# A change to a kernel

A Trainium2 kernel in raw Bass. Each change is traced through the code before it is run; then its result is given, and at the end why.

## The inputs

From the reference program:

~~~python
D_MODEL = 1024
BATCH = 1
SEQ = 256
DEPTH = 2
CHUNK = 64
HEAD_DIM = 64
MIX_WIDTH = D_MODEL
A_WIDTH = 3 * MIX_WIDTH // 8
B_WIDTH = 3 * MIX_WIDTH // 8
LRU_WIDTH = MIX_WIDTH - A_WIDTH - B_WIDTH
A_HEADS = A_WIDTH // HEAD_DIM
A_KV_HEADS = 2
A_GROUP = A_HEADS // A_KV_HEADS
B_HEADS = B_WIDTH // HEAD_DIM
WINDOW = 128
WINDOW_CHUNKS = WINDOW // CHUNK
B_LEFT_CHUNKS = 8
B_BAND = (B_LEFT_CHUNKS + 1) * CHUNK
REL_CLIP = 256
LRU_BLOCKS = 4
LRU_BLOCK_W = LRU_WIDTH // LRU_BLOCKS
CONV_WIDTH = 4
LRU_C = 8.0
ROT_DIM = HEAD_DIM // 4
ROPE_THETA = 500000.0
N_MEM = 256
CROSS_HEADS = 4
CROSS_HEAD_DIM = D_MODEL // CROSS_HEADS
D_FF = ((8 * D_MODEL // 3 + 127) // 128) * 128
EPS = 1e-6
NEG_INF = -1e30
MIX_SIZES = [A_WIDTH, A_KV_HEADS * HEAD_DIM, A_KV_HEADS * HEAD_DIM,
             B_WIDTH, B_WIDTH, B_WIDTH,
             LRU_WIDTH, LRU_WIDTH]
MIX_IN = sum(MIX_SIZES)
MIX_SPLITS = [int(v) for v in np.cumsum(MIX_SIZES)[:-1]]
~~~

The reference program's inputs, by name, type and shape:

~~~text
x: float32 [1, 256, 1024]
mem: float32 [1, 256, 1024]
ffn1_norm: float32 [2, 1024]
ffn1_w_in: float32 [2, 1024, 5632]
ffn1_w_out: float32 [2, 2816, 1024]
mix_norm: float32 [2, 1024]
w_in: float32 [2, 1024, 2304]
attn_sinks: float32 [2, 6]
rel_bias: float32 [2, 6, 513]
conv_w: float32 [2, 4, 256]
conv_b: float32 [2, 256]
rg_a_w: float32 [2, 4, 64, 64]
rg_a_b: float32 [2, 256]
rg_x_w: float32 [2, 4, 64, 64]
rg_x_b: float32 [2, 256]
lru_lambda: float32 [2, 256]
group_norm: float32 [2, 1024]
w_out: float32 [2, 1024, 1024]
cross_norm: float32 [2, 1024]
mem_norm: float32 [2, 1024]
w_cq: float32 [2, 1024, 1024]
w_ckv: float32 [2, 1024, 2048]
w_co: float32 [2, 1024, 1024]
ffn2_norm: float32 [2, 1024]
ffn2_w_in: float32 [2, 1024, 5632]
ffn2_w_out: float32 [2, 2816, 1024]
final_norm: float32 [1024]
~~~

## The kernel

This version passes the check below. Parts that the changes do not touch are left out, as marked.

~~~python
from contextlib import ExitStack
import numpy as np
import concourse.bass as bass
from concourse import mybir
F32 = mybir.dt.float32
F32R = mybir.dt.float32r
ALU = mybir.AluOpType
ACT = mybir.ActivationFunctionType
AX_X = mybir.AxisListType.X
P = 128
D = 1024
SEQ = 256
DEPTH = 2
TT = SEQ // P
KD = D // P
CHUNK = 64
HD = 64
# ... lines 18 to 25 left out
D_FF = 2816
# ... lines 27 to 31 left out
SLOTS = 3
FFN_STEPS = D_FF // 256
FFN_UNITS = 3 * FFN_STEPS
U_FFN1 = 0
U_CK = [33, 43, 44, 45]
U_V = 34
# ... lines 38 to 40 left out
U_CV = [46, 52]
U_WOUT = 48
U_CQ = 54
U_CO = 58
U_FFN2 = 62
# ... lines 46 to 48 left out
SMALL = S_RG + 4 * P
C_ID, C_FLIP, C_ROT, C_COS, C_SIN, C_MASK = 0, 128, 256, 384, 640, 896
CONSTS = C_MASK + 256
ACC = [0, 1, 2, 3]
GU = [4, 5]
# ... lines 54 to 64 stand in the diff
def slot_of(pos):
    return pos % SLOTS
def prior_unit(pos):
    if pos >= SLOTS:
# ... lines 69 to 75 stand in the diff
        def sem(name):
            return ctx.enter_context(nc.semaphore(name))
# ... lines 78 to 80 left out
        resid = sb("resid", [P, TT, D])
        xn = sb("xn", [P, TT, D])
        pair = sb("pair", [P, KD, 2 * SEQ], F32R)
        gain_row = sb("gain_row", [P, 2, D])
        mem_pair = sb("mem_pair", [P, KD, 2 * SEQ], F32R)
# ... lines 86 to 94 left out
        consts = sb("consts", [P, CONSTS])
        small = sb("small", [P, SMALL])
# ... lines 97 to 101 left out
        neg_max = sb("neg_max", [P, TT, N_HEADS])
        denom = sb("denom", [P, TT, N_HEADS])
        sink_exp = sb("sink_exp", [P, TT, A_HEADS])
        sp = sb("sp", [P, 32])
        ps = ctx.enter_context(nc.psum_tensor("ps", [P, 8, 512], F32))
        silu = ffn_tmp[:, 0:512].rearrange("p (t n) -> p t n", t=2)
        hid = ffn_tmp[:, 512:1024].rearrange("p (t n) -> p t n", t=2)
        conv_in = ffn_tmp[:, 0:518].rearrange("p (c n) -> p c n", c=LT)
        conv_out = ffn_tmp[:, 518:1030].rearrange("p (c n) -> p c n", c=LT)
        conv_in_flat = ffn_tmp[:, 0:512]
# ... lines 112 to 114 left out
        lru = cv[:, :, :].rearrange("p t (a n) -> p (t a) n", a=2)
        qk_a_raw = mix[:, 0:1024].rearrange("p (j n) -> p j n", j=4)
        qk_a = mix[:, 1024:2048].rearrange("p (j n) -> p j n", j=4)
        qk_b = mix[:, 2048:3584].rearrange("p (j n) -> p j n", j=6)
        v_ab = mix[:, 3584:4608].rearrange("p (t n) -> p t n", t=TT)
        cq = mix[:, 0:2048].rearrange("p (k n) -> p k n", k=KD)
        hankel = mix[:, 0:1536].rearrange("p (g n) -> p g n", g=B_HEADS)
        ident = consts[:, C_ID:C_ID + P]
        flip = consts[:, C_FLIP:C_FLIP + P]
        rot_t = consts[:, C_ROT:C_ROT + P]
# ... lines 125 to 132 stand in the diff
        hi_ready, lo_ready, unit_used = sem("hi_ready"), sem("lo_ready"), sem("unit_used")
        small_landed = sem("small_landed")
        squares_ready, rstd_ready, xn_ready = sem("squares_ready"), sem("rstd_ready"), sem("xn_ready")
        xn_turned, pair_hi_ready, pair_lo_ready = sem("xn_turned"), sem("pair_hi_ready"), sem("pair_lo_ready")
        gate_up_ready, silu_ready, hid_ready = sem("gate_up_ready"), sem("silu_ready"), sem("hid_ready")
        hid_turned, hid_hi_ready, hid_lo_ready = sem("hid_turned"), sem("hid_hi_ready"), sem("hid_lo_ready")
        acc_ready, resid_ready = sem("acc_ready"), sem("resid_ready")
        kv_kept = sem("kv_kept")
        proj_kept, xr_kept = sem("proj_kept"), sem("xr_kept")
        conv_ready, gates_ready, gates_exp_ready = sem("conv_ready"), sem("gates_ready"), sem("gates_exp_ready")
        sig_ready, decay_ready, gain2_ready, root_ready = (
            sem("sig_ready"), sem("decay_ready"), sem("gain2_ready"), sem("root_ready"))
        cube_ready, gelu_tanh_ready, y_lru_ready, y_lru_turned = (
            sem("cube_ready"), sem("gelu_tanh_ready"), sem("y_lru_ready"), sem("y_lru_turned"))
        lam_ready, lam_exp_ready, decay_scale_ready = sem("lam_ready"), sem("lam_exp_ready"), sem("decay_scale_ready")
        rope_turned, rope_ready = sem("rope_turned"), sem("rope_ready")
        scores_ready, max_ready, probs_ready = sem("scores_ready"), sem("max_ready"), sem("probs_ready")
        probs_turned, probs_t_kept = sem("probs_turned"), sem("probs_t_kept")
        y_kept, cq_kept = sem("y_kept"), sem("cq_kept")
        y_ready, sink_ready, sink_exp_ready = sem("y_ready"), sem("sink_ready"), sem("sink_exp_ready")
# ... lines 153 to 165 stand in the diff
                sp_eng.dma_start(
                    raw[:, s, :],
# ... lines 168 to 182 stand in the diff
            sp_eng.wait_ge(stored, 16 * TT)
        @block.gpsimd
        def _(pool):
# ... lines 186 to 188 left out
            def roots(before, t, width, signal):
                cols = rstd[:, t, 0:width]
# ... lines 191 to 202 left out
        def _(act):
            def after_unit(layer, pos, turn=0):
                act.wait_ge(unit_used, layer * UNITS + turn * SLOTS + pos + 1 + CREDIT)
            def split_hi(layer, pos, turn=0):
                s = slot_of(pos)
                act.wait_ge(raw_landed[s], (layer * SLOT_USES[s] + turn + pos // SLOTS + 1) * 16)
                act.wait_ge(unit_used, layer * UNITS + turn * SLOTS + prior_unit(pos) + 1 + CREDIT)
                nc.scalar.activation(w_hi[:, s, :], raw[:, s, :], ACT.Copy).then_inc(hi_ready, 1)
            def squares(layer, n, t, source):
# ... lines 212 to 221 stand in the diff
                    nc.scalar.activation(target[:, 4 * b:4 * b + 4, t * P:(t + 1) * P],
                                         ps[:, banks[2 * t + b], :].rearrange("p (k n) -> p k n", k=4),
                                         ACT.Copy).then_inc(pair_hi_ready, 1)
            def load_gains(layer, n):
                act.dma_start(gain_row[:, n % 2, :],
                              gains_dram[bass.ds(layer * N_NORM + n, 1), :].rearrange("a d -> (a d)").partition_broadcast(P))\
                   .then_inc(gain_row_landed[n % 2], 16)
# ... lines 229 to 259 left out
            def copy(out_ap, in_ap, signal):
                nc.scalar.activation(out_ap, in_ap, ACT.Copy).then_inc(signal, 1)
# ... lines 262 to 286 left out
            def keep_probs_t(layer, i):
                n = 384 if i < 12 else 512
                act.wait_ge(probs_turned, layer * N_HEADS + i + 1)
                copy(probs_t[:, i % 2, 0:n], ps[:, TP[i % 2], 0:n], probs_t_kept)
            def o_hi(layer, h):
# ... lines 292 to 313 stand in the diff
                    squares(layer, MEM, t, y)
                load_gains(layer, MIX)
                def first_step_extras():
# ... lines 317 to 333 stand in the diff
                    copy(out_ap, src.rearrange("p (c n) -> p c n", c=2) if shape else src, proj_kept)
# ... lines 335 to 356 left out
                def lru_decay():
                    act.wait_ge(sig_ready, layer + 1)
                    for c in range(LT):
                        for j, func in ((2, ACT.Exp), (3, ACT.Tanh)):
                            ins = nc.scalar.activation(lru[:, j, c * SEQ:(c + 1) * SEQ], lru[:, 0, c * SEQ:(c + 1) * SEQ],
                                                       func, scale=sp[:, 18 + c:19 + c])
                    ins.then_inc(decay_ready, 1)
                def lru_root():
# ... lines 365 to 446 stand in the diff
            for t in range(TT):
                act.wait_ge(resid_ready, DEPTH * N_RESID + t + 1)
                nc.scalar.activation(xn[:, t, :], resid[:, t, :], ACT.Square, scale=D ** -0.5,
                                     accum_out=sums[:, t, 0:1]).then_inc(last_squares, 1)
        @block.vector
        def _(dve):
            steps = [0]
            def step(ins):
                ins.then_inc(dve_step, 1)
                steps[0] += 1
            def after_step(layer):
                dve.wait_ge(dve_step, layer * N_DVE + steps[0])
            def after_unit(layer, pos, turn=0):
                dve.wait_ge(unit_used, layer * UNITS + turn * SLOTS + pos + 1 + CREDIT)
            def split_lo(layer, pos, turn=0):
                s = slot_of(pos)
                dve.wait_ge(hi_ready, layer * UNITS + turn * SLOTS + pos + 1)
                nc.vector.tensor_tensor(w_lo[:, s, :], raw[:, s, :], w_hi[:, s, :].bitcast(F32),
                                        ALU.subtract).then_inc(lo_ready, 1)
            def scale_rows(layer, n, t, source=resid, target=xn):
# ... lines 467 to 469 left out
                for g, (lo_, hi_) in enumerate(GROUPS if n == GROUP else ((0, D),)):
                    ins = nc.vector.scalar_tensor_tensor(out=target[:, t, lo_:hi_], in0=source[:, t, lo_:hi_],
# ... lines 472 to 474 left out
            def keep_low(layer, n, t, target=pair, banks=XB):
                for b in range(2):
                    dve.wait_ge(pair_hi_ready, (layer * N_NORM + n) * 4 + 2 * t + b + 1)
                    nc.vector.tensor_tensor(target[:, 4 * b:4 * b + 4, SEQ + t * P:SEQ + (t + 1) * P],
                                            ps[:, banks[2 * t + b], :].rearrange("p (k n) -> p k n", k=4),
                                            target[:, 4 * b:4 * b + 4, t * P:(t + 1) * P].bitcast(F32),
                                            ALU.subtract).then_inc(pair_lo_ready, 1)
# ... lines 482 to 499 stand in the diff
                    nc.vector.tensor_tensor(hid[:, t, :], silu[:, t, :], ps[:, GU[t], 256:512],
                                            ALU.mult).then_inc(hid_ready, 1)
            def hid_lo(layer, f, it):
                dve.wait_ge(hid_hi_ready, layer * N_HT + f * FFN_STEPS + it + 1)
                nc.vector.tensor_tensor(hid_pair[:, :, SEQ:2 * SEQ], ps[:, TP[0], :].rearrange("p (k n) -> p k n", k=2),
                                        hid_pair[:, :, 0:SEQ].bitcast(F32), ALU.subtract).then_inc(hid_lo_ready, 1)
# ... lines 506 to 578 left out
            def keep_y(layer, g):
                dve.wait_ge(y_ready, 2 * layer + g + 1)
                for t in range(TT):
                    scale = denom[:, t, 6 * g:6 * g + 6].unsqueeze(2).to_broadcast([P, 6, HD])
                    ins = nc.vector.tensor_tensor(
                        y[:, t, g * 384:(g + 1) * 384].rearrange("p (h d) -> p h d", h=6),
                        ps[:, ACC[t], 0:384].rearrange("p (h d) -> p h d", h=6), scale, ALU.mult)
# ... lines 586 to 599 stand in the diff
                def first_step_extras():
# ... lines 601 to 619 stand in the diff
                after_unit(layer, U_XR)
# ... lines 621 to 624 left out
                for j in range(4):
                    for c in range(LT):
# ... lines 627 to 631 left out
                        ins = nc.vector.scalar_tensor_tensor(out=conv_out[:, c, :], in0=conv_in[:, c, j:j + SEQ], scalar=w,
# ... lines 633 to 644 left out
                after_step(layer)
# ... lines 646 to 667 stand in the diff
                    square = conv_in_flat
                    step(nc.vector.tensor_tensor(square, lru[:, 2, :], lru[:, 2, :], ALU.mult))
# ... lines 670 to 676 stand in the diff
                    step(nc.vector.scalar_tensor_tensor(out=gelu, in0=gelu, scalar=1.0, in1=gate, op0=ALU.add, op1=ALU.mult))
                def lru_scan():
# ... lines 679 to 682 left out
                    for c in range(LT):
                        cols = slice(c * SEQ, (c + 1) * SEQ)
# ... lines 685 to 687 left out
                    nc.vector.scalar_tensor_tensor(out=xn[:, 1, 0:512], in0=gelu, scalar=0.5, in1=lru[:, 0, :],
                                                   op0=ALU.mult, op1=ALU.mult).then_inc(y_lru_ready, 1)
                for i in range(12 + 1):
                    if i < 12:
# ... lines 692 to 740 stand in the diff
                keep_low(layer, CROSS, 0)
# ... lines 742 to 745 left out
                def head_max(i):
                    dve.wait_ge(scores_ready, layer * N_HEADS + i + 1)
                    step(nc.vector.reduce_max(row_max[:, :, i], ps[:, GU[i % 2], :].rearrange("p (t n) -> p t n", t=2), AX_X))
                    after_step(layer)
                    nc.vector.tensor_scalar(neg_max[:, :, i], row_max[:, :, i], -1.0 / 16, None, ALU.mult).then_inc(max_ready, 1)
                def scale_probs(i):
                    dve.wait_ge(probs_ready, layer * N_HEADS + i + 1)
                    step(nc.vector.reciprocal(denom[:, :, i], denom[:, :, i]))
                    after_step(layer)
                    for t in range(TT):
                        cols = probs[:, i % 2, t * 256:(t + 1) * 256]
                        ins = nc.vector.tensor_scalar(cols, cols, denom[:, t, i:i + 1], None, ALU.mult)
                    ins.then_inc(probs_scaled, 1)
                def o_lo(h):
                    dve.wait_ge(o_hi_ready, layer * CROSS_HEADS + h + 1)
                    nc.vector.tensor_tensor(pair[:, 2 * h:2 * h + 2, SEQ:2 * SEQ],
# ... lines 762 to 803 stand in the diff
                        p = pos + half
# ... lines 805 to 807 left out
                        if norm is not None:
# ... lines 809 to 814 stand in the diff
                            k = 4 * half + kk
# ... lines 816 to 842 left out
            def accumulate(layer, pos, source, k0, first, last, turn=0):
                for t in range(TT):
                    accumulate_tile(layer, pos, source, k0, t, first, last, turn)
# ... lines 846 to 859 left out
            def feature_major(layer, pos, source, bank):
                for c in range(2):
                    feature_half(layer, pos, source, bank, c)
            def turn_rows(layer, n, t, source=xn, banks=XB):
                pe.wait_ge(xn_ready, (layer * N_NORM + n) * TT + t + 1)
                for b in range(2):
                    for kk in range(4):
                        k = 4 * b + kk
                        ins = nc.tensor.transpose(ps[:, banks[2 * t + b], kk * P:(kk + 1) * P],
                                                  source[:, t, k * P:(k + 1) * P], ident)
                    ins.then_inc(xn_turned, 1)
            def pair_ready(layer, n, t, b):
# ... lines 872 to 877 stand in the diff
                nc.tensor.matmul(ps[:, TP[1], :], flip, hankel[:, 2 * j:2 * j + 2, :].rearrange("p g n -> p (g n)"),
# ... lines 879 to 886 left out
            def ffn(layer, f, first, norm):
# ... lines 888 to 913 left out
                hidden_ready(FFN_STEPS - 1)
# ... lines 915 to 932 stand in the diff
                feature_major(layer, U_AQK[1], pair, ACC[3])
# ... lines 934 to 1013 left out
                for i in range(12 + 2):
# ... lines 1015 to 1026 left out
                        ins.then_inc(y_lru_turned, 1)
                    if i >= 2:
# ... lines 1029 to 1058 stand in the diff
                    if h >= 2:
                        pe.wait_ge(probs_ready, layer * N_HEADS + i - 1)
# ... lines 1061 to 1065 left out
                def weigh_cross(h):
                    b = h % 2
                    pe.wait_ge(probs_t_kept, layer * N_HEADS + 12 + h + 1)
                    for c in range(2):
                        for r in range(TT):
                            f = slice(h * 256 + c * P, h * 256 + (c + 1) * P)
# ... lines 1072 to 1102 stand in the diff
def _token_columns(w):
    return w.reshape(2, 4, P, 512).transpose(0, 2, 1, 3).reshape(2, P, UNIT)
def _rows(w):
    return w.reshape(-1, 2, P, D).transpose(0, 2, 1, 3).reshape(-1, P, UNIT)
def _ffn_units(w_in, w_out):
    cols = [_token_columns(np.concatenate([w_in[:, 256 * i:256 * i + 256], w_in[:, D_FF + 256 * i:D_FF + 256 * i + 256]], 1))
# ... lines 1109 to 1120 left out
    qk_b = np.concatenate([q_b, k_b], 1)
# ... lines 1122 to 1163 left out
def kernel(**inputs):
# ... lines 1165 to 1167 left out
    arrays = {
        "x": a["x"], "mem": a["mem"],
# ... lines 1170 to 1178 stand in the diff
    args = [nc.dram_tensor(f"in_{n}", v.shape, F32, kind="ExternalInput").ap() for n, v in arrays.items()]
# ... lines 1180 to 1183 left out
~~~

## The check

Each version is built for the chip and then run in the instruction-level simulator with its race detector on. The run must end, and the outputs must be finite and agree with the reference within bounds. A version can fail by a data race, a semaphore race, a deadlock, NaN or inf, wrong values, a read of memory that it has not written, or a refusal by the build. The simulator fills memory that was never written with NaN and refuses most reads of bytes that still belong to an earlier tile.

## Change 1, to the kernel above

~~~diff
--- before.py
+++ after.py
@@ -54,11 +54,12 @@
 TP = [6, 7]
 XB = GU + TP
 A_ORDER = [0, 3, 1, 4, 2, 5]
-KV_BANK = [TP[1], ACC[3], ACC[2], ACC[3], ACC[2], ACC[3], ACC[0], ACC[1]]
+KV_BANK = [ACC[0], ACC[3], ACC[2], ACC[3], ACC[2], ACC[3], ACC[0], ACC[1]]
 FFN1, MEM, MIX, GROUP, CROSS, FFN2 = range(6)
 N_NORM, N_RESID, N_GU, N_HT, N_KV, N_PROJ, N_HEADS, N_Y = 6, 8, 4 * FFN_STEPS, 2 * FFN_STEPS, 8, 8, 16, 4
+CQ_BANK = [ACC[2], ACC[3], ACC[0], ACC[1]]
 GROUPS = ((0, 384), (384, 768), (768, 1024))
-N_DVE = 96
+N_DVE = 100
 CREDIT = 3
 def col(i):
     return A_ORDER[i] if i < A_HEADS else i
@@ -69,7 +70,7 @@
         return pos - SLOTS
     last = max(q for q in range(UNITS) if q % SLOTS == pos % SLOTS)
     return last - UNITS
-def trunk_kernel(nc, x, mem, stream, small_dram, gains_dram, rel_dram, final_gain, consts_dram, out):
+def trunk_kernel(nc, x, mem, stream, small_dram, gains_dram, rel_dram, consts_dram, out):
     with ExitStack() as ctx:
         def sb(name, shape, dt=F32):
             return ctx.enter_context(nc.sbuf_tensor(name, shape, dt))
@@ -125,8 +126,9 @@
         cos = consts[:, C_COS:C_COS + SEQ]
         sin = consts[:, C_SIN:C_SIN + SEQ]
         window_mask = consts[:, C_MASK:C_MASK + 256]
-        consts_landed, x_landed, mem_landed, hankel_landed = (
-            sem("consts_landed"), sem("x_landed"), sem("mem_landed"), sem("hankel_landed"))
+        ident_landed, consts_landed, mem_landed, hankel_landed = (
+            sem("ident_landed"), sem("consts_landed"), sem("mem_landed"), sem("hankel_landed"))
+        x_landed = [sem("x_landed0"), sem("x_landed1")]
         gain_row_landed = [sem("gain_row_landed0"), sem("gain_row_landed1")]
         flip_ready, bias_kept, root_consts_ready = sem("flip_ready"), sem("bias_kept"), sem("root_consts_ready")
         raw_landed = [sem(f"raw_landed{s}") for s in range(SLOTS)]
@@ -153,13 +155,13 @@
         probs_scaled, o_ready, o_hi_ready, o_lo_ready = (
             sem("probs_scaled"), sem("o_ready"), sem("o_hi_ready"), sem("o_lo_ready"))
         dve_step, pool_step, act_step = sem("dve_step"), sem("pool_step"), sem("act_step")
-        last_squares, last_rstd, result_ready, gain_landed, stored = (
-            sem("last_squares"), sem("last_rstd"), sem("result_ready"), sem("gain_landed"), sem("stored"))
+        last_squares, last_rstd, result_ready, stored = (
+            sem("last_squares"), sem("last_rstd"), sem("result_ready"), sem("stored"))
         block = ctx.enter_context(nc.Block())
         @block.sync
         def _(sp_eng):
-            sp_eng.dma_start(resid[:, :, :], x.rearrange("b (t p) d -> p (b t) d", p=P)).then_inc(x_landed, 16)
-            sp_eng.dma_start(consts[:, :], consts_dram).then_inc(consts_landed, 16)
+            sp_eng.dma_start(resid[:, 0, :], x[0, 0:P, :]).then_inc(x_landed[0], 16)
+            sp_eng.dma_start(consts[:, 0:P], consts_dram[:, 0:P]).then_inc(ident_landed, 16)
             def load_unit(layer, pos, turn=0):
                 s = slot_of(pos)
                 sp_eng.wait_ge(lo_ready, layer * UNITS + turn * SLOTS + prior_unit(pos) + 1 + CREDIT)
@@ -168,15 +170,14 @@
                     stream[bass.ds(layer * UNITS + turn * SLOTS + pos, 1), :, :].rearrange("a p n -> p (a n)"),
                 ).then_inc(raw_landed[s], 16)
             with sp_eng.Fori(0, DEPTH) as layer:
-                for pos in range(SLOTS):
-                    load_unit(layer, pos)
+                load_unit(layer, 0)
+                load_unit(layer, 1)
+                load_unit(layer, 2)
                 with sp_eng.Fori(0, UNITS // SLOTS - 1) as turn:
                     for s in range(SLOTS):
                         load_unit(layer, SLOTS + s, turn)
                 for pos in range(UNITS // SLOTS * SLOTS, UNITS):
                     load_unit(layer, pos)
-            sp_eng.wait_ge(xn_ready, ((DEPTH - 1) * N_NORM + GROUP + 1) * TT)
-            sp_eng.dma_start(y[:, 0, :], final_gain.partition_broadcast(P)).then_inc(gain_landed, 16)
             for t in range(TT):
                 sp_eng.wait_ge(result_ready, t + 1)
                 sp_eng.dma_start(out[0, t * P:(t + 1) * P, :], xn[:, t, :]).then_inc(stored, 16)
@@ -212,10 +213,9 @@
                 ins = nc.scalar.activation(xn[:, t, :], source[:, t, :], ACT.Square, scale=D ** -0.5,
                                            accum_out=sums[:, t, 0:1])
                 ins.then_inc(squares_ready, 1)
-            def residual_squares(layer, n, use):
-                for t in range(TT):
-                    act.wait_ge(resid_ready, layer * N_RESID + 2 * use + t + 1)
-                    squares(layer, n, t, resid)
+            def residual_squares(layer, n, use, t):
+                act.wait_ge(resid_ready, layer * N_RESID + 2 * use + t + 1)
+                squares(layer, n, t, resid)
             def keep_high(layer, n, t, target=pair, banks=XB):
                 for b in range(2):
                     act.wait_ge(xn_turned, (layer * N_NORM + n) * 4 + 2 * t + b + 1)
@@ -292,22 +292,25 @@
                 act.wait_ge(o_ready, layer * CROSS_HEADS + h + 1)
                 nc.scalar.activation(pair[:, 2 * h:2 * h + 2, 0:SEQ], ps[:, TP[h % 2], :].rearrange("p (c n) -> p c n", c=2),
                                      ACT.Copy).then_inc(o_hi_ready, 1)
+            act.dma_start(gain_row[:, 0, :], gains_dram[0:1, :].rearrange("a d -> (a d)").partition_broadcast(P))\
+               .then_inc(gain_row_landed[0], 16)
+            act.dma_start(resid[:, 1, :], x[0, P:2 * P, :]).then_inc(x_landed[1], 16)
+            act.dma_start(consts[:, P:CONSTS], consts_dram[:, P:CONSTS]).then_inc(consts_landed, 16)
             with act.Fori(0, DEPTH) as layer:
+                act.wait_ge(resid_ready, layer * N_RESID + 1)
+                squares(layer, FFN1, 0, resid)
+                act.dma_start(small[:, :], small_dram[bass.ds(layer, 1), :, :].rearrange("a p n -> p (a n)"))\
+                   .then_inc(small_landed, 16)
                 split_hi(layer, 0)
-                for t in range(TT):
-                    act.wait_ge(resid_ready, layer * N_RESID + t + 1)
-                    if t == 0:
-                        load_gains(layer, FFN1)
-                        act.dma_start(small[:, :], small_dram[bass.ds(layer, 1), :, :].rearrange("a p n -> p (a n)"))\
-                           .then_inc(small_landed, 16)
-                    squares(layer, FFN1, t, resid)
+                act.wait_ge(resid_ready, layer * N_RESID + 2)
+                squares(layer, FFN1, 1, resid)
                 load_gains(layer, MEM)
                 act.dma_start(y[:, :, :], mem.rearrange("b (t p) d -> p (b t) d", p=P)).then_inc(mem_landed, 16)
                 table = 2 * REL_CLIP + 1
                 act.dma_start(hankel, bass.AP(rel_dram.tensor, layer * (B_HEADS * table) + 1,
                                               [[1, P], [table, B_HEADS], [1, 256]])).then_inc(hankel_landed, 16)
+                keep_high(layer, FFN1, 0)
                 split_hi(layer, 1)
-                keep_high(layer, FFN1, 0)
                 keep_high(layer, FFN1, 1)
                 act.wait_ge(mem_landed, (layer + 1) * 16)
                 for t in range(TT):
@@ -317,17 +320,18 @@
                     for t in range(TT):
                         keep_high(layer, MEM, t, mem_pair, ACC)
                     load_gains(layer, GROUP)
-                    act.wait_ge(lam_ready, layer + 1)
-                    nc.scalar.activation(sp[:, 4:6], sp[:, 2:4], ACT.Exp).then_inc(lam_exp_ready, 1)
                 ffn(layer, 0, U_FFN1, first_step_extras)
                 split_hi(layer, 34)
-                residual_squares(layer, MIX, 1)
+                residual_squares(layer, MIX, 1, 0)
+                split_hi(layer, 35)
+                residual_squares(layer, MIX, 1, 1)
+                keep_high(layer, MIX, 0)
                 keep_kv(layer, 0)
-                split_hi(layer, 35)
-                keep_high(layer, MIX, 0)
+                split_hi(layer, 36)
                 keep_high(layer, MIX, 1)
                 load_gains(layer, CROSS)
-                split_hi(layer, 36)
+                act.wait_ge(lam_ready, layer + 1)
+                nc.scalar.activation(sp[:, 4:6], sp[:, 2:4], ACT.Exp).then_inc(lam_exp_ready, 1)
                 def keep_proj(i, out_ap, bank, shape=None):
                     after_unit(layer, (U_V + 1, U_V + 1, U_GATE, *U_AQK, *U_BQK)[i])
                     src = ps[:, bank, :]
@@ -365,82 +369,80 @@
                     act.wait_ge(gain2_ready, layer + 1)
                     nc.scalar.activation(lru[:, 3, :], lru[:, 3, :], ACT.Sqrt, scale=-1.0).then_inc(root_ready, 1)
                 for i in range(12 + 1):
+                    if i == 1:
+                        keep_proj(6, qk_b[:, 2:4, :], ACC[3], 2)
+                        split_hi(layer, 44)
+                    if i == 3:
+                        keep_proj(7, qk_b[:, 4:6, :], ACC[2], 2)
+                        split_hi(layer, 45)
+                    if i in (5, 7, 9):
+                        keep_kv(layer, (i - 3) // 2)
+                        split_hi(layer, 46 + (i - 5) // 2)
+                    if i >= 1:
+                        keep_probs_t(layer, i - 1)
                     if i < 12:
                         head_probs(layer, i)
-                    if i >= 1:
-                        keep_probs_t(layer, i - 1)
                     if i == 0:
-                        keep_proj(6, qk_b[:, 2:4, :], ACC[3], 2)
-                        split_hi(layer, 44)
-                    if i == 1:
                         lru_decay()
-                    if i == 2:
-                        keep_proj(7, qk_b[:, 4:6, :], ACC[2], 2)
-                        split_hi(layer, 45)
-                    if i == 3:
+                    if i == 4:
                         lru_root()
-                    if i == 4:
-                        keep_kv(layer, 1)
-                        split_hi(layer, 46)
                     if i == 6:
-                        keep_kv(layer, 2)
-                        split_hi(layer, 47)
                         act.wait_ge(sink_ready, layer + 1)
                         nc.scalar.activation(sink_exp[:, :, :], sink_exp[:, :, :], ACT.Exp).then_inc(sink_exp_ready, 1)
-                    if i == 8:
-                        keep_kv(layer, 3)
-                        split_hi(layer, 48)
                 for t in range(TT):
                     act.wait_ge(y_kept, N_Y * layer + 3 + t)
                     for g, (lo_, hi_) in enumerate(GROUPS):
                         ins = nc.scalar.activation(xn[:, t, lo_:hi_], y[:, t, lo_:hi_], ACT.Square,
                                                    scale=(hi_ - lo_) ** -0.5, accum_out=sums[:, t, g:g + 1])
                     ins.then_inc(squares_ready, 1)
+                keep_high(layer, GROUP, 0)
+                keep_high(layer, GROUP, 1)
+                split_hi(layer, 49)
                 keep_kv(layer, 4)
-                split_hi(layer, 49)
                 keep_kv(layer, 5)
-                keep_high(layer, GROUP, 0)
+                load_gains(layer, FFN2)
                 split_hi(layer, 50)
-                keep_high(layer, GROUP, 1)
-                load_gains(layer, FFN2)
                 split_hi(layer, 51)
                 split_hi(layer, 52)
                 split_hi(layer, 53)
-                residual_squares(layer, CROSS, 2)
-                keep_kv(layer, 6)
-                keep_kv(layer, 7)
+                residual_squares(layer, CROSS, 2, 0)
+                residual_squares(layer, CROSS, 2, 1)
                 split_hi(layer, 54)
                 keep_high(layer, CROSS, 0)
                 keep_high(layer, CROSS, 1)
                 split_hi(layer, 55)
+                keep_kv(layer, 6)
+                keep_kv(layer, 7)
                 split_hi(layer, 56)
+                load_gains(layer, N_NORM)
                 def keep_queries(u):
                     after_unit(layer, U_CQ + u)
-                    copy(cq[:, 2 * u:2 * u + 2, :], ps[:, ACC[u], :].rearrange("p (c n) -> p c n", c=2), cq_kept)
+                    copy(cq[:, 2 * u:2 * u + 2, :], ps[:, CQ_BANK[u], :].rearrange("p (c n) -> p c n", c=2), cq_kept)
                 keep_queries(0)
                 split_hi(layer, 57)
+                head_probs(layer, 12)
                 keep_queries(1)
-                head_probs(layer, 12)
                 split_hi(layer, 58)
-                keep_queries(2)
                 head_probs(layer, 13)
                 keep_probs_t(layer, 12)
+                keep_queries(2)
                 split_hi(layer, 59)
-                keep_queries(3)
+                o_hi(layer, 0)
                 keep_probs_t(layer, 13)
                 head_probs(layer, 14)
+                o_hi(layer, 1)
+                keep_queries(3)
                 split_hi(layer, 60)
-                o_hi(layer, 0)
+                keep_probs_t(layer, 14)
                 head_probs(layer, 15)
-                keep_probs_t(layer, 14)
-                o_hi(layer, 1)
+                split_hi(layer, 61)
+                o_hi(layer, 2)
                 keep_probs_t(layer, 15)
-                o_hi(layer, 2)
                 o_hi(layer, 3)
-                split_hi(layer, 61)
                 split_hi(layer, 62)
-                residual_squares(layer, FFN2, 3)
+                residual_squares(layer, FFN2, 3, 0)
                 split_hi(layer, 63)
+                residual_squares(layer, FFN2, 3, 1)
                 keep_high(layer, FFN2, 0)
                 keep_high(layer, FFN2, 1)
                 ffn(layer, 1, U_FFN2)
@@ -482,18 +484,17 @@
             def keep_bias(layer, j):
                 dve.wait_ge(flip_ready, layer * 3 + j + 1)
                 nc.vector.tensor_copy(bias[:, j * 512:(j + 1) * 512], ps[:, TP[1], :]).then_inc(bias_kept, 1)
-            def add_residual(layer, use, scale):
-                for t in range(TT):
-                    if t == 0:
-                        dve.wait_ge(acc_ready, layer * (N_RESID // TT) + use + 1)
-                    else:
-                        after_unit(layer, (U_FFN1 + FFN_UNITS - 1, U_WOUT + 3, U_CO + 3, U_FFN2 + FFN_UNITS - 1)[use])
-                    for c in range(2):
-                        cols = slice(c * 512, (c + 1) * 512)
-                        ins = nc.vector.scalar_tensor_tensor(out=resid[:, t, cols], in0=ps[:, ACC[2 * t + c], :],
-                                                             scalar=scale, in1=resid[:, t, cols],
-                                                             op0=ALU.mult, op1=ALU.add)
-                    ins.then_inc(resid_ready, 1)
+            def add_residual(layer, use, scale, t):
+                if t == 0:
+                    dve.wait_ge(acc_ready, layer * (N_RESID // TT) + use + 1)
+                else:
+                    after_unit(layer, (U_FFN1 + FFN_UNITS - 1, U_WOUT + 3, U_CO + 3, U_FFN2 + FFN_UNITS - 1)[use])
+                for c in range(2):
+                    cols = slice(c * 512, (c + 1) * 512)
+                    ins = nc.vector.scalar_tensor_tensor(out=resid[:, t, cols], in0=ps[:, ACC[2 * t + c], :],
+                                                         scalar=scale, in1=resid[:, t, cols],
+                                                         op0=ALU.mult, op1=ALU.add)
+                ins.then_inc(resid_ready, 1)
             def ffn_step(layer, f, it):
                 for t in range(TT):
                     dve.wait_ge(silu_ready, layer * N_GU + (f * FFN_STEPS + it) * TT + t + 1)
@@ -586,14 +587,15 @@
                     if g == 1 or t == 1:
                         ins.then_inc(y_kept, 1)
             dve.sem_inc(lo_ready, CREDIT)
-            dve.wait_ge(x_landed, 16)
-            dve.sem_inc(resid_ready, TT)
+            for t in range(TT):
+                dve.wait_ge(x_landed[t], 16)
+                dve.sem_inc(resid_ready, 1)
             with dve.Fori(0, DEPTH) as layer:
+                scale_rows(layer, FFN1, 0)
                 split_lo(layer, 0)
-                scale_rows(layer, FFN1, 0)
+                keep_low(layer, FFN1, 0)
                 scale_rows(layer, FFN1, 1)
                 split_lo(layer, 1)
-                keep_low(layer, FFN1, 0)
                 keep_low(layer, FFN1, 1)
                 for t in range(TT):
                     scale_rows(layer, MEM, t, y, y)
@@ -601,19 +603,20 @@
                     keep_bias(layer, 0)
                     for t in range(TT):
                         keep_low(layer, MEM, t, mem_pair, ACC)
-                    decay_scale(layer)
                     keep_bias(layer, 1)
                 ffn(layer, 0, U_FFN1, first_step_extras)
-                add_residual(layer, 0, 0.5)
                 split_lo(layer, 34)
+                add_residual(layer, 0, 0.5, 0)
+                add_residual(layer, 0, 0.5, 1)
                 scale_rows(layer, MIX, 0)
-                scale_rows(layer, MIX, 1)
                 split_lo(layer, 35)
                 keep_low(layer, MIX, 0)
+                scale_rows(layer, MIX, 1)
                 keep_low(layer, MIX, 1)
                 dve.wait_ge(bias_kept, 3 * layer + 3)
                 step(nc.vector.memset(bias[0:64, :].rearrange("p (h n) -> p h n", n=256)[:, :, 192:256], NEG))
                 split_lo(layer, 36)
+                decay_scale(layer)
                 split_lo(layer, 37)
                 split_lo(layer, 38)
                 step(nc.vector.memset(conv_in[:, :, 0:3], 0.0))
@@ -646,22 +649,26 @@
                 nc.vector.tensor_tensor(gelu, gelu, gate, ALU.mult).then_inc(cube_ready, 1)
                 split_lo(layer, 40)
                 split_lo(layer, 41)
+                dve.wait_ge(consts_landed, 16)
                 dve.wait_ge(proj_kept, layer * N_PROJ + 5)
                 over4 = lambda a: a.unsqueeze(1).to_broadcast([P, 4, SEQ])
                 step(nc.vector.tensor_tensor(qk_a[:, :, :], qk_a_raw[:, :, :], over4(cos), ALU.mult))
-                split_lo(layer, 42)
+                dve.wait_ge(gates_exp_ready, layer + 1)
+                step(nc.vector.tensor_scalar(lru[:, 0, :], lru[:, 0, :], 1.0, None, ALU.add))
+                after_step(layer)
+                nc.vector.reciprocal(lru[:, 0, :], lru[:, 0, :]).then_inc(sig_ready, 1)
                 dve.wait_ge(rope_turned, layer + 1)
-                after_step(layer)
                 step(nc.vector.tensor_tensor(qk_a_raw[:, :, :], ps[:, TP[0]:TP[1] + 1, :].rearrange("p b (c n) -> p (b c) n", c=2),
                                              over4(sin), ALU.mult))
                 after_step(layer)
                 nc.vector.tensor_tensor(qk_a[:, :, :], qk_a[:, :, :], qk_a_raw[:, :, :], ALU.add).then_inc(rope_ready, 1)
+                split_lo(layer, 42)
                 split_lo(layer, 43)
-                def lru_sigmoids():
-                    dve.wait_ge(gates_exp_ready, layer + 1)
-                    step(nc.vector.tensor_scalar(lru[:, 0:2, :], lru[:, 0:2, :], 1.0, None, ALU.add))
+                def lru_input_gate(c):
+                    cols = lru[:, 1, c * SEQ:(c + 1) * SEQ]
+                    step(nc.vector.tensor_scalar(cols, cols, 1.0, None, ALU.add))
                     after_step(layer)
-                    nc.vector.reciprocal(lru[:, 0:2, :], lru[:, 0:2, :]).then_inc(sig_ready, 1)
+                    step(nc.vector.reciprocal(cols, cols))
                 def lru_input_gain():
                     dve.wait_ge(decay_ready, layer + 1)
                     m = lru[:, 3, :]
@@ -670,7 +677,8 @@
                     after_step(layer)
                     nc.vector.scalar_tensor_tensor(out=m, in0=square, scalar=1.0, in1=m, op0=ALU.add,
                                                    op1=ALU.mult).then_inc(gain2_ready, 1)
-                    dve.wait_ge(sig_ready, layer + 1)
+                def lru_inputs():
+                    after_step(layer)
                     step(nc.vector.tensor_tensor(lru[:, 1, :], lru[:, 1, :],
                                                  conv_out[:, :, :].rearrange("p c n -> p (c n)"), ALU.mult))
                     dve.wait_ge(gelu_tanh_ready, layer + 1)
@@ -692,49 +700,45 @@
                         if i >= 2:
                             dve.wait_ge(probs_turned, layer * N_HEADS + i - 1)
                         head_logits(layer, i)
+                    if i in (1, 3, 5, 7, 9):
+                        split_lo(layer, 44 + (i - 1) // 2)
                     if i == 0:
-                        lru_sigmoids()
-                        split_lo(layer, 44)
-                    if i == 1:
+                        lru_input_gate(0)
+                    if i == 2:
+                        lru_input_gate(1)
                         lru_input_gain()
-                    if i == 2:
-                        split_lo(layer, 45)
-                    if i == 3:
-                        lru_scan()
                     if i == 4:
-                        split_lo(layer, 46)
+                        lru_inputs()
                     if i == 5:
                         dve.wait_ge(max_ready, layer * N_HEADS + 6)
                         for t in range(TT):
                             ins = nc.vector.tensor_tensor(sink_exp[:, t, :], neg_max[:, t, 0:6],
                                                           small[:, S_SINK:S_SINK + 6], ALU.add)
                         ins.then_inc(sink_ready, 1)
+                    if i == 6:
+                        lru_scan()
                     if i == 7:
                         dve.wait_ge(sink_exp_ready, layer + 1)
                         step(nc.vector.tensor_tensor(denom[:, :, 0:6], denom[:, :, 0:6], sink_exp[:, :, :], ALU.add))
                         after_step(layer)
                         step(nc.vector.reciprocal(denom[:, :, 0:6], denom[:, :, 0:6]))
+                    if i == 8:
                         after_step(layer)
                         keep_y(layer, 0)
-                        split_lo(layer, 47)
-                    if i == 9:
-                        split_lo(layer, 48)
                 dve.wait_ge(probs_ready, layer * N_HEADS + 12)
                 step(nc.vector.reciprocal(denom[:, :, 6:12], denom[:, :, 6:12]))
                 dve.wait_ge(y_lru_turned, layer + 1)
                 nc.vector.tensor_copy(y[:, :, 768:1024], ps[:, ACC[2], :].rearrange("p (t n) -> p t n", t=2)).then_inc(y_kept, 1)
                 after_step(layer)
                 keep_y(layer, 1)
-                split_lo(layer, 49)
                 scale_rows(layer, GROUP, 0, y)
                 scale_rows(layer, GROUP, 1, y)
                 keep_low(layer, GROUP, 0)
-                split_lo(layer, 50)
                 keep_low(layer, GROUP, 1)
-                split_lo(layer, 51)
-                split_lo(layer, 52)
-                split_lo(layer, 53)
-                add_residual(layer, 1, 1.0)
+                for u in range(49, 54):
+                    split_lo(layer, u)
+                add_residual(layer, 1, 1.0, 0)
+                add_residual(layer, 1, 1.0, 1)
                 scale_rows(layer, CROSS, 0)
                 scale_rows(layer, CROSS, 1)
                 split_lo(layer, 54)
@@ -762,42 +766,44 @@
                                             ps[:, TP[h % 2], :].rearrange("p (c n) -> p c n", c=2),
                                             pair[:, 2 * h:2 * h + 2, 0:SEQ].bitcast(F32), ALU.subtract).then_inc(o_lo_ready, 1)
                 head_max(12)
+                scale_probs(12)
                 split_lo(layer, 58)
                 head_max(13)
-                scale_probs(12)
+                scale_probs(13)
                 split_lo(layer, 59)
-                scale_probs(13)
+                o_lo(0)
                 head_max(14)
+                scale_probs(14)
+                o_lo(1)
+                head_max(15)
                 split_lo(layer, 60)
-                scale_probs(14)
-                o_lo(0)
-                head_max(15)
-                o_lo(1)
                 scale_probs(15)
+                split_lo(layer, 61)
                 o_lo(2)
                 o_lo(3)
-                split_lo(layer, 61)
                 split_lo(layer, 62)
-                add_residual(layer, 2, 1.0)
+                add_residual(layer, 2, 1.0, 0)
                 scale_rows(layer, FFN2, 0)
+                add_residual(layer, 2, 1.0, 1)
+                keep_low(layer, FFN2, 0)
                 scale_rows(layer, FFN2, 1)
                 split_lo(layer, 63)
-                keep_low(layer, FFN2, 0)
                 keep_low(layer, FFN2, 1)
                 ffn(layer, 1, U_FFN2)
-                add_residual(layer, 3, 0.5)
+                add_residual(layer, 3, 0.5, 0)
+                add_residual(layer, 3, 0.5, 1)
                 assert steps[0] == N_DVE, steps
-            dve.wait_ge(gain_landed, 16)
+            dve.wait_ge(gain_row_landed[0], (DEPTH * (N_NORM // 2) + 1) * 16)
             for t in range(TT):
                 dve.wait_ge(last_rstd, t + 1)
                 nc.vector.scalar_tensor_tensor(out=xn[:, t, :], in0=resid[:, t, :], scalar=rstd[:, t, 0:1],
-                                               in1=y[:, 0, :], op0=ALU.mult, op1=ALU.mult).then_inc(result_ready, 1)
+                                               in1=gain_row[:, 0, :], op0=ALU.mult, op1=ALU.mult).then_inc(result_ready, 1)
         @block.tensor
         def _(pe):
             def unit_split(layer, pos, turn=0):
                 pe.wait_ge(lo_ready, layer * UNITS + turn * SLOTS + pos + 1 + CREDIT)
-            def token_major(layer, pos, source, banks, norm=None, first_tile=None, turn=0, before=None, tiles=range(TT)):
-                for t in tiles:
+            def token_major(layer, pos, source, banks, norm=None, first_tile=None, turn=0, before=None, next_norm=None):
+                for t in range(TT):
                     if before:
                         before(t)
                     for half in range(2):
@@ -809,6 +815,8 @@
                             if t == 0 and half == 1:
                                 turn_rows(layer, norm, 1)
                             pair_ready(layer, norm, t, half)
+                        if next_norm is not None and t == 1:
+                            turn_rows(layer, next_norm, half)
                         whi = w_hi[:, s, :].rearrange("p (k n) -> p k n", k=4)
                         wlo = w_lo[:, s, :].rearrange("p (k n) -> p k n", k=4)
                         for kk in range(4):
@@ -872,6 +880,7 @@
                 pe.wait_ge(pair_lo_ready, (layer * N_NORM + n) * 4 + 2 * t + b + 1)
             def turn_bias(layer, j):
                 if j == 0:
+                    pe.wait_ge(consts_landed, 16)
                     pe.wait_ge(hankel_landed, (layer + 1) * 16)
                 else:
                     pe.wait_ge(bias_kept, layer * 3 + j)
@@ -915,18 +924,19 @@
                 accumulate(layer, first + FFN_UNITS - 1, hid_pair, 0, False, True)
             def mem_keys(layer, i, c):
                 feature_half(layer, U_CK[i], mem_pair, KV_BANK[i], c)
-            def mem_values(layer, half):
-                token_major(layer, U_CV[half], mem_pair, KV_BANK[4 + 2 * half:6 + 2 * half])
+            def mem_values(layer, half, next_norm):
+                token_major(layer, U_CV[half], mem_pair, KV_BANK[4 + 2 * half:6 + 2 * half], next_norm=next_norm)
             pe.sem_inc(unit_used, CREDIT)
-            pe.wait_ge(consts_landed, 16)
+            pe.wait_ge(ident_landed, 16)
             with pe.Fori(0, DEPTH) as layer:
                 ffn(layer, 0, U_FFN1, FFN1)
+                pe.wait_ge(resid_ready, layer * N_RESID + 2 + 1)
+                mem_keys(layer, 0, 0)
+                turn_rows(layer, MIX, 0)
+                mem_keys(layer, 0, 1)
                 pe.wait_ge(bias_kept, layer * 3 + 3)
-                mem_keys(layer, 0, 0)
-                mem_keys(layer, 0, 1)
-                turn_rows(layer, MIX, 0)
+                token_major(layer, U_V, pair, GU, MIX)
                 pe.wait_ge(kv_kept, layer * N_KV + 1)
-                token_major(layer, U_V, pair, GU, MIX)
                 feature_major(layer, U_XR, pair, ACC[0])
                 feature_major(layer, U_GATE, pair, ACC[1])
                 feature_major(layer, U_AQK[0], pair, ACC[2])
@@ -1029,30 +1039,23 @@
                         weigh_values(i - 2)
                 pe.wait_ge(y_kept, N_Y * layer + 2)
                 pe.wait_ge(kv_kept, layer * N_KV + 4)
-                mem_values(layer, 0)
-                def mixed(j, t):
-                    if j % 2 == 0:
-                        pair_ready(layer, GROUP, t, j // 2)
-                    accumulate_tile(layer, U_WOUT + j, pair, 2 * j, t, j == 0, j == 3)
-                turn_rows(layer, GROUP, 0)
-                mixed(0, 0)
-                turn_rows(layer, GROUP, 1)
-                mixed(1, 0)
-                mixed(2, 0)
-                pe.wait_ge(kv_kept, layer * N_KV + 6)
-                for j in range(3):
-                    mixed(j, 1)
-                mixed(3, 0)
-                mixed(3, 1)
+                mem_values(layer, 0, GROUP)
+                for j in range(4):
+                    for t in range(TT):
+                        if j % 2 == 0:
+                            pair_ready(layer, GROUP, t, j // 2)
+                        if (j, t) == (0, 1):
+                            pe.wait_ge(kv_kept, layer * N_KV + 6)
+                        accumulate_tile(layer, U_WOUT + j, pair, 2 * j, t, j == 0, j == 3)
                 pe.wait_ge(resid_ready, layer * N_RESID + 2 + 3)
-                mem_values(layer, 1)
-                turn_rows(layer, CROSS, 0)
-                turn_rows(layer, CROSS, 1)
-                def queries(j):
+                mem_values(layer, 1, CROSS)
+                pair_ready(layer, CROSS, 1, 1)
+                def queries(j, c):
                     if j == 0:
-                        pair_ready(layer, CROSS, 1, 1)
+                        pe.wait_ge(resid_ready, layer * N_RESID + 2 + 4)
+                    if j == 2:
                         pe.wait_ge(kv_kept, layer * N_KV + 8)
-                    feature_major(layer, U_CQ + j, pair, ACC[j])
+                    feature_half(layer, U_CQ + j, pair, CQ_BANK[j], c)
                 def cross_scores(h):
                     i = 12 + h
                     pe.wait_ge(cq_kept, layer * CROSS_HEADS + h + 1)
@@ -1072,31 +1075,39 @@
                             ins = nc.tensor.matmul(ps[:, TP[b], c * SEQ:(c + 1) * SEQ], cv[:, r, f],
                                                    probs_t[:, b, r * SEQ:(r + 1) * SEQ], start=(r == 0), stop=(r == 1))
                     ins.then_inc(o_ready, 1)
-                def cross_out(j):
-                    if j == 0:
+                def cross_out(j, t):
+                    if j == 0 and t == 0:
                         pe.wait_ge(cq_kept, (layer + 1) * CROSS_HEADS)
                     pe.wait_ge(o_lo_ready, layer * CROSS_HEADS + j + 1)
-                    accumulate(layer, U_CO + j, pair, 2 * j, j == 0, j == 3)
-                queries(0)
-                queries(1)
+                    accumulate_tile(layer, U_CO + j, pair, 2 * j, t, j == 0, j == 3)
+                queries(0, 0)
+                queries(0, 1)
+                queries(1, 0)
                 cross_scores(0)
-                queries(2)
+                queries(1, 1)
+                queries(2, 0)
                 cross_scores(1)
                 turn_probs(12)
-                queries(3)
+                queries(2, 1)
+                weigh_cross(0)
                 turn_probs(13)
+                queries(3, 0)
                 cross_scores(2)
-                weigh_cross(0)
+                weigh_cross(1)
+                queries(3, 1)
                 turn_probs(14)
                 cross_scores(3)
-                weigh_cross(1)
-                cross_out(0)
+                cross_out(0, 0)
+                cross_out(0, 1)
+                weigh_cross(2)
                 turn_probs(15)
-                weigh_cross(2)
-                cross_out(1)
+                cross_out(1, 0)
+                cross_out(1, 1)
                 weigh_cross(3)
-                cross_out(2)
-                cross_out(3)
+                cross_out(2, 0)
+                cross_out(3, 0)
+                cross_out(2, 1)
+                cross_out(3, 1)
                 ffn(layer, 1, U_FFN2, FFN2)
 def _feature_columns(w):
     return w.reshape(KD, P, 256).transpose(1, 0, 2).reshape(1, P, UNIT)
@@ -1170,9 +1181,8 @@
         "stream": np.concatenate([_layer_stream(a, l) for l in range(DEPTH)], 0),
         "small": np.stack([_small(a, l) for l in range(DEPTH)]),
         "gains": np.stack([a[n][l] for l in range(DEPTH) for n in (
-            "ffn1_norm", "mem_norm", "mix_norm", "group_norm", "cross_norm", "ffn2_norm")]),
+            "ffn1_norm", "mem_norm", "mix_norm", "group_norm", "cross_norm", "ffn2_norm")] + [a["final_norm"]]),
         "rel": np.ascontiguousarray(a["rel_bias"][:, :, ::-1]),
-        "final_norm": a["final_norm"],
         "constants": _constants(),
     }
     nc = _bacc.Bacc("TRN2", target_bir_lowering=False, num_devices=1)
~~~

### Trace

1. The diff, hunk by hunk.
 - `KV_BANK[0]` becomes ACC[0]. `CQ_BANK` = ACC[2], [3], [0], [1]. N_DVE is 100, and the `final_gain` argument is gone.
 - Semaphores: `ident_landed` is new, `x_landed` is now a pair, `gain_landed` is gone. SP loads half of resid and the identity. ACT loads gain row 0, the other half, and the rest of the constants.
 - ACT: `residual_squares` works per tile. Splits, `keep_high`, `keep_kv`, the lam Exp, and the attention and cross sequences are reordered. `load_gains(layer, N_NORM)` is new.
 - DVE: `add_residual` works per tile. `decay_scale`, the sigmoids, `lru_inputs`, `lru_scan` and the splits move. The final gain is read from gain_row.
 - PE: `next_norm` in token_major; `mem_keys(0)` in ACC[0]; the WOUT order; `queries(j, c)`, `weigh_cross` and `cross_out(j, t)` interleaved anew.
 - Host: final_norm is appended to gains.

2. Gains. Does row `layer * N_NORM + N_NORM` exist? Layer 0 gives row 6, which is FFN1 of layer 1. Layer 1 gives row 12, the last of 13, which is final_norm. Slot 0 receives 1 + 3 per layer = 7 loads, and the last wait is (2*3+1)*16 = 112. The N_NORM load follows `keep_high(layer, CROSS, 1)`, which needs the CROSS rows already scaled. No two slot 0 loads are in flight together.

3. Start. DVE waits on each x half and then increments resid_ready by one. PE transposes only need `consts[:, 0:P]`, covered by `ident_landed`. cos and sin follow `dve.wait_ge(consts_landed, 16)`, and flip follows the same wait in `turn_bias`. rot_t and the mask are read in left-out code, after `turn_bias` in PE order and after the rope wait in DVE order. Covered.

4. MIX start. `mem_keys(0)` writes ACC[0] after resid_ready 8L+3, which is 2 initial increments plus use 0, tile 0. `turn_rows(MIX, 0)` writes only GU. TP follows `bias_kept` 3L+3, and XR reuses ACC[0] after `kv_kept` 8L+1. ACT's `split_hi(36)` needs unit 33 used, which comes after `mem_keys(0, 1)`. The lam pair stands after split 36 on both engines, and lru_decay reads sp only later. No cycle shows, though the body of `decay_scale` is left out.

5. Attention loop. Does placing `keep_probs_t(i-1)` before `head_probs(i)` hang? The relative order is unchanged for keep_proj and keep_kv: keep_proj(7), for one, formerly ended trip 2, and now opens trip 3 before `keep_probs_t(2)`. DVE splits 44 to 48 at i = 1, 3, 5, 7, 9. Unit 44 writes ACC[2], which is free only after proj 7 is kept at ACT trip 3, so lo 44 at DVE trip 1 is early enough. `lru_scan` at i = 6 feeds transposes into ACC[2], whose keys are kept at ACT trip 7. The exact PE trip is left out, but a correct one lies after trip 6.

6. GROUP and WOUT. `mem_values(layer, 0, GROUP)` turns tile 0 into GU and tile 1 into TP, while its own output goes to ACC[2] and ACC[3]. WOUT (0,0) writes ACC[0] and ACC[1], freed by keep_y(1), which precedes xn_ready. (0,1) waits for kv_kept 8L+6. Pair waits run 1, 3, then 2, 4 at j = 2. In order.

7. CROSS start. `mem_values(layer, 1, CROSS)` uses ACC[0] and ACC[1] after resid_ready 8L+5. Query 0 uses ACC[2] after 8L+6, and query 2 uses ACC[0] after kv_kept 8L+8. The banks hold.

8. Cross sequence, waits. PE issues queries(2,1), weigh_cross(0), turn_probs(13), queries(3,0), cross_scores(2), weigh_cross(1), queries(3,1), turn_probs(14), cross_scores(3). ACT runs keep_queries(2), split 59, o_hi(0), keep_probs_t(13), head_probs(14), o_hi(1), keep_queries(3). DVE runs scale 13, split 59, o_lo(0), head_max(14), scale 14, o_lo(1). Each wait is met by an earlier item on its engine, so there is no hang here.

9. Cross sequence, memory. What does `weigh_cross(0)` release? It ends `ins.then_inc(o_ready, 1)`. On ACT, o_hi(0) has one wait, `act.wait_ge(o_ready, layer * CROSS_HEADS + h + 1)`, and then writes `pair[:, 2 * h:2 * h + 2, 0:SEQ]`, that is pair k = 0, 1, high half. Formerly `queries(3)` stood before `weigh_cross(0)` on PE, so PE's in-order completion protected pair. Now `feature_half(layer, U_CQ + j, pair, CQ_BANK[j], c)` for j = 3 comes after it, twice, with pair as source holding the normalised CROSS rows.

10. Does another ACT wait cover it? Before o_hi(0) come `keep_queries(2)`, meaning unit 56 used, and `split_hi(layer, 59)`, whose prior unit is 56. The wait on unit 57 is in `keep_queries(3)`, after both o_hi(0) and o_hi(1). So ACT can overwrite pair[:, 0:2, 0:256] while PE reads it for queries(3,0), and pair[:, 2:4] by o_hi(1) against queries(3,1). For o_lo(0), DVE waits `o_hi_ready` and writes the low half without waiting for unit 57 either. The Trainium skill's overview says the engines are independent processors ordered only by semaphores, and that unsynced access to the same memory is a real hazard.

11. Could queries(3,0) be done anyway? turn_probs(13) stands between it and weigh_cross(0) and waits on DVE's scaling, but that delays queries(3,0) further, and ACT needs only o_ready. Nothing orders the write after the reads. If the write lands first, query head 3 is computed from head 0's attention output, which would also give wrong values.

12. Rest. cross_out(2,0), (3,0), (2,1), (3,1) keep unit order 60, 61 on tile 1, given that unit_used rises on the last tile. The counting line is left out. The final gain read is covered by step 2.

13. Weighing. One fault was found, on every layer: `pair` is overwritten by o_hi(0), o_hi(1) and their low parts, unordered with the reads of queries(3, 0) and queries(3, 1). The race detector should meet it in layer 0, before any output comparison. Wrong values rank second. The forecast is a data race.

Verdict before the run: it fails with a data race (chance of passing: 5 in 100).

### Result

The version failed with a data race.

~~~text
RaceCondition: Single-core race (core 0)
WRITE(pair) without proper synchronization with prior op READ(pair) which is PE instruction #1959, but this WRITE is only synchronized with PE instructions through #1953.
Prior Instruction I-3950 :  PE Matmult out=[dt.float32@ps_set+512:[[4096, 128], [1, 256]]] in=[dt.float32r@pair_set:[[4096, 128], [1, 256]], dt.float32r@w_lo_set:[[6144, 128], [1, 128]]] start_tensor_calc=False stop_tensor_calc=False tile_size=(128, 128) tile_position=(0, 0) 
Current Instruction I-976 : ACT Activation wait:S[o_ready]>=R[Activation_tmp_973] out=[dt.float32r@pair_set:[[4096, 128], [512, 2], [1, 256]]] in=[dt.float32@ps_set+3072:[[4096, 128], [1, 512]], 0, 1, 0] func=ActivationFunctionType.Copy  update:S[o_hi_ready]++1
~~~

## Trying a fix

Steps 9 to 11 found this. The ACT write is `o_hi(0)`, from TP[0] (`ps_set+3072`) into `pair` k = 0, 1, ordered only through PE #1953. PE #1959 is a `queries(3, 0)` matmul into ACC[1] (`ps_set+512`). Both o_ready increments must follow `queries(3, 1)`; an ACT wait for unit 57 would deadlock against `weigh_cross(1)`.

~~~diff
--- before.py
+++ after.py
@@ -1090,10 +1090,10 @@
                 turn_probs(12)
                 queries(2, 1)
-                weigh_cross(0)
                 turn_probs(13)
                 queries(3, 0)
                 cross_scores(2)
+                queries(3, 1)
+                weigh_cross(0)
                 weigh_cross(1)
-                queries(3, 1)
                 turn_probs(14)
                 cross_scores(3)
~~~

Each `o_ready` increment now follows the last read of the CROSS rows, and `o_lo` follows through `o_hi_ready`. The risk is a deadlock: `cross_scores(2)` needs `keep_queries(2)`, which ACT issues before `o_hi(0)`, and `weigh_cross(1)` needs `keep_probs_t(13)`, whose `turn_probs(13)` stays ahead. No count or bank changes. TP reuse by `turn_probs(14)` likely keeps its left-out wait. A later fault hidden by this one remains possible, so a pass is likely but not certain. Chance of passing: 85 in 100.

The patched version passed the check.

The run confirms that the race is gone and that the reordered waits do not deadlock; the patched version was not run on a chip. The patch cures the fault. It gives up the placing of `weigh_cross(0)` ahead of `queries(3, 0)` and of `weigh_cross(1)` ahead of `queries(3, 1)`. The try's "must follow" is too strict. A wait for unit 57 before `o_hi(0)` deadlocks because `keep_probs_t(13)`, which `weigh_cross(1)` needs, stands behind it on ACT. By the printed lines, the wait would also order the writes if `keep_probs_t(13)` were moved ahead of it; that was not run. The forecast guessed at the left-out wait of `turn_probs(14)`; no run tested it alone.

## Why change 1 failed

The deciding rule comes from the code and the message: a semaphore orders only what precedes its increment. Before the change `queries(3)` preceded `weigh_cross(0)` on PE, and the TensorE page of the Trainium skill has matmuls complete in program order, so `o_ready` covered those reads.

A chip can be harmed: `turn_probs(13)` holds the reads back while ACT may write. Wrong query values there were not run.

The trace in hindsight. Steps 9 and 10 decided it, and they hold.

Step 5 is true that `keep_proj` and `keep_kv` keep their order against `head_probs` and `keep_probs_t`, but that does not answer its own question. Before, `head_probs(3)` came ahead of `keep_probs_t(2)`; now it follows. The hang question was therefore not traced, though the patched version keeps that order and ran to the end. Against other ACT work "unchanged" is false: `lru_decay()` now precedes `keep_proj(6, ...)`, and the sink Exp now precedes `keep_kv(layer, 2)`.

Steps 3, 4, 5 and 12 lean on left-out bodies. The patched version leaves `mem_keys`, WOUT and the gain rows as the change made them, and its pass settles those doubts for the simulator. The race by `o_hi(1)` is likely and not named in the message; the patch orders that write too.

To carry over. When a matmul that raises a semaphore is moved ahead of other matmuls on TensorE, list what the waiting engine then overwrites, and check that every remaining reader of those bytes is still issued before the increment or covered by another wait.
